# A change to a kernel

A Trainium2 kernel in raw Bass. Each change is traced through the code before it is run; then its result is given, and at the end why.

## The inputs

From the reference program:

~~~python
D_MODEL = 1024
BATCH = 1
SEQ = 512
DEPTH = 2
CONV_CH = D_MODEL // 2
CONV_WIDTH = 31
DIFF_HEADS = 4
DIFF_HEAD_DIM = (D_MODEL // 2) // DIFF_HEADS // 2
DIFF_QK = 2 * DIFF_HEADS * DIFF_HEAD_DIM
DIFF_V = DIFF_HEADS * 2 * DIFF_HEAD_DIM
ROPE_THETA = 500000.0
ROT_DIM = DIFF_HEAD_DIM // 4
GDN_HEADS = 4
GDN_HEAD_DIM = (D_MODEL // 2) // GDN_HEADS
GDN_W = GDN_HEADS * GDN_HEAD_DIM
GDN_CONV = 4
GDN_CHUNK = 64
FOX_HEADS = 4
FOX_HEAD_DIM = (D_MODEL // 2) // FOX_HEADS
FOX_W = FOX_HEADS * FOX_HEAD_DIM
Q_BLOCK = 128
D_FF = ((8 * D_MODEL + 3 * 256 - 1) // (3 * 256)) * 256
EVEN_IN = 2 * CONV_CH + 2 * DIFF_QK + DIFF_V
ODD_IN = 4 * GDN_W + 2 * GDN_HEADS + 3 * FOX_W + FOX_HEADS
MIX_W = CONV_CH + DIFF_V
kernel_name = 'hybrid_conformer_diffattn_gdn_fox'
~~~

The reference program's inputs, by name, type and shape:

~~~text
x: float32 [1, 512, 1024]
mix_norm_w: float32 [2, 1024]
ffn_norm_w: float32 [2, 1024]
final_norm_w: float32 [1024]
w_in_even: float32 [1, 1024, 2560]
conv_w: float32 [1, 31, 512]
conv_b: float32 [1, 512]
conv_ln_w: float32 [1, 512]
conv_ln_b: float32 [1, 512]
lambda_q1: float32 [1, 64]
lambda_k1: float32 [1, 64]
lambda_q2: float32 [1, 64]
lambda_k2: float32 [1, 64]
diff_subln_w: float32 [1, 128]
gdn_conv_w: float32 [1, 4, 1536]
w_in_odd: float32 [1, 1024, 3596]
gdn_a_log: float32 [1, 4]
gdn_dt_bias: float32 [1, 4]
gdn_norm_w: float32 [1, 128]
fox_forget_bias: float32 [1, 4]
w_out: float32 [2, 1024, 1024]
w_gate: float32 [2, 1024, 2816]
w_up: float32 [2, 1024, 2816]
w_down: float32 [2, 2816, 1024]
~~~

## The kernel

This version passes the check below. Parts that the changes do not touch are left out, as marked.

~~~python
import math
import numpy as np
import concourse.bass as bass
from concourse import mybir
P = 128
S = 512
D = 1024
NB = S // P
KD = D // P
FF = 2816
KF = FF // P
H = 4
TAPS, GTAPS = 31, 4
TILE = 1024
# ... lines 15 to 17 left out
T_GU0 = T_OUT0 + KD
T_DN0 = T_GU0 + 2 * KF
T_IN1 = T_DN0 + KF
T_OUT1 = T_IN1 + 29
T_GU1 = T_OUT1 + KD
T_DN1 = T_GU1 + 2 * KF
N_TILES = T_DN1 + KF
E_IN0 = 0
E_OUT0 = E_IN0 + 20
E_GU0 = E_OUT0 + KD
E_DN0 = E_GU0 + 2 * KF
E_IN1 = E_DN0 + KD
E_OUT1 = E_IN1 + 28
E_GU1 = E_OUT1 + KD
E_DN1 = E_GU1 + 2 * KF
HEAD_TILE = 4
RING = 4
# ... lines 35 to 41 stand in the diff
V_CONVB = V_CONVW + 4 * TAPS + 4
V_LNW = V_CONVB + 4
V_LNB = V_LNW + 4
V_SUBLN = V_LNB + 4
V_GCONV = V_SUBLN + 1
V_GNORM = V_GCONV + 12 * GTAPS
# ... lines 48 to 53 left out
GROUPS, SHIFTS, TAP_STEPS = 4, 4, 6
# ... lines 55 to 59 left out
UNROLLED = 28
# ... lines 61 to 78 left out
    return sum(len(gdn_made(engine, j)) for j in range(i % 2, i, 2)) + gdn_made(engine, i).index(name) + 1
# ... lines 80 to 91 left out
        kind = slot[0]
        last = SLOTS[n - 1] if n else ("q", 1)
        after = [[], [], [], []]
# ... lines 95 to 160 left out
def odd_streams():
# ... lines 162 to 169 left out
    gated = [item for a in range(NB) for item in (("gy", a), ("gy_lo", a))]
# ... lines 171 to 177 left out
def shape_constants():
# ... lines 179 to 189 left out
    const = np.concatenate(parts, axis=1).astype(np.float32)
    half = 8
    inv = (1.0 / (np.float32(500000.0) ** (np.arange(half, dtype=np.float32) / half))).astype(np.float32)
    ang = np.arange(S, dtype=np.float32)[:, None] * inv[None, :]
    cos, sin = np.cos(ang).astype(np.float32).T, np.sin(ang).astype(np.float32).T
    rc, rs, perm = np.ones((P, S)), np.zeros((P, S)), np.zeros((P, P))
    for p in range(P):
        q = p % 64
        if q < half:
            rc[p], rs[p], perm[p + half, p] = cos[q], -sin[q], 1.0
        elif q < 2 * half:
# ... lines 201 to 207 stand in the diff
    SC_FOX = float(DH) ** -0.5
    SC_DIFF = 0.125
    size = {f32: 4, f32r: 4, bf16: 2}
    def at(name, shape, dt, offset):
        t = nc.alloc_sbuf_tensor_at(name, [P] + list(shape), dt, offset=offset)
        return t, offset + (int(np.prod(shape)) * size[dt] + 31) // 32 * 32
    base = 16512
    xT, p = at("xT", [KD, S], f32, base)
    raw, p = at("raw", [RAW, TILE], f32, p)
    wring, p = at("wring", [RING, 2, TILE], f32r, p)
    at_H = p
    HH, p = at("HH", [KD, 2, S], f32r, p)
    consts, p = at("consts", [5 + len(LEVELS), P], f32, p)
    at_work = p
    hbuf, p = at("hbuf", [2, S], f32, p)
    sqb, p = at("sqb", [2, S], f32, p)
    squares, _ = at("squares", [4, S], f32, at_work)
    ssq, p = at("ssq", [S], f32, p)
# ... lines 226 to 228 left out
    at_A = p = (p + 2848 - at_H % 256 + 255) // 256 * 256 + at_H % 256
    AA, p = at("AA", [KF, 2, S], f32r, p)
    gbuf, p = at("gbuf", [2, S], f32, p)
    ubuf, p = at("ubuf", [2, S], f32, p)
# ... lines 233 to 236 left out
    rtok, q = at("rtok", [NB], f32, q)
    nst, q = at("nst", [NB], f32, q)
    lam, q = at("lam", [8], f32, q)
    lst, q = at("lst", [8], f32, q)
# ... lines 241 to 243 left out
    ost, q = at("ost", [2, 16], f32, q)
# ... lines 245 to 263 left out
    rope, q = at("rope", [2 * S + P], f32, q)
# ... lines 265 to 269 left out
    first_raw, _ = at("first_raw", [FIRST - RAW, TILE], f32, q)
# ... lines 271 to 280 left out
    cw, _ = at("cw", [4 * GROUPS * TAP_STEPS, 32], f32, at_A + 4 * 2 * S * 4)
# ... lines 282 to 291 left out
    y_low, _ = at("y_low", [H, S], f32r, at_M)
    y_high, _ = at("y_high", [H, S], f32r, at_M + H * S * 4)
# ... lines 294 to 296 left out
    fbuf, _ = at("fbuf", [2, S], f32, at_z)
    FT, _ = at("FT", [2, NB, P], f32, at_z + 2 * S * 4)
    zT, q = at("zT", [H, S], f32, q)
    last_fox, _ = at("last_fox", [2, S], f32r, q)
# ... lines 301 to 304 left out
    cin, _ = at("cin", [S + GTAPS - 1], f32, at_A)
    hrow, _ = at("hrow", [S], f32, at_z)
    rows, q = at("rows", [H, P], f32r, at_A + 3 * 2 * S * 4)
    pairs, q = at("pairs", [2, 4 * NB * H], f32r, q)
    pick, q = at("pick", [16], f32r, q)
    assert q <= at_A + 4 * 2 * S * 4
    q = at_A + 4 * 2 * S * 4
    G8, q = at("G8", [8, H, P], f32, q)
    assert q == at_M
# ... lines 314 to 320 stand in the diff
    lmask = {b: consts[:, 5 + n].bitcast(i32) for n, b in enumerate(LEVELS)}
    def over_heads(ap):
        return ap.unsqueeze(1).broadcast_to([P, H, P])
    def per_head(ap):
        return ap.unsqueeze(2).broadcast_to([P, H, P])
    def blk(b):
        return slice(b * P, (b + 1) * P)
# ... lines 328 to 331 left out
    def vcol(n):
        return vec[:, n:n + 1]
# ... lines 334 to 338 left out
    def sem(name):
        if name not in sems:
            sems[name] = nc.alloc_semaphore(name)
        return sems[name]
    def slot_round(t):
        return t // RING + 1
    def raw_count(t):
        return 16 * (t // RAW + 1 if t < RAW else t // RAW)
# ... lines 347 to 352 left out
    first_loaded = [sem(f"first_loaded{n}") for n in range(FIRST - RAW)]
    gdn_mm, gdn_act, gdn_dve, gdn_pool = [[sem(f"gdn{n}_{e}") for n in range(2)] for e in ("products", "act", "dve", "pool")]
    const_loaded, vec_loaded, rope_loaded, small_loaded = map(sem, ("const_loaded", "vec_loaded", "rope_loaded", "small_loaded"))
    raw_loaded = [sem(f"raw_loaded{n}") for n in range(RAW)]
    hi_ready = [sem(f"hi_ready{n}") for n in range(RING)]
    lo_ready = [sem(f"lo_ready{n}") for n in range(RING)]
    tile_used, evacuated = sem("tile_used"), sem("evacuated")
    feed_hi, feed_sq, ssq_done, h_ready = map(sem, ("feed_hi", "feed_sq", "ssq_done", "h_ready"))
    norm_sum, norm_ms, norm_sqrt, norm_tok, norm_bc, norm_rstd = map(
        sem, ("norm_sum", "norm_ms", "norm_sqrt", "norm_tok", "norm_bc", "norm_rstd"))
    y_ready = sem("y_ready")
    down_done = sem("down_done")
    out_done = sem("out_done")
    dchain = sem("dve_chain")
    UNITS = [(h, i) for h in range(H) for i in range(NB)]
    FINAL = 4
# ... lines 369 to 379 left out
    def _(sp):
        def load_x(part):
            n0, n1 = X_PART.index(part), KD - X_PART[::-1].index(part)
            sp.dma_start(xT[:, n0:n1], x_d[:, n0:n1]).then_inc(x_loaded[part], 16)
        sp.dma_start(vec[:], vec_d).then_inc(vec_loaded, 16)
        load_x(0)
        sp.dma_start(raw[:, 0, 0:S], w_d[0][:, 0:S]).then_inc(sem("half_loaded"), 16)
        load_x(1)
        sp.dma_start(raw[:, 0, S:TILE], w_d[0][:, S:TILE]).then_inc(raw_loaded[0], 16)
        load_x(2)
        sp.dma_start(raw[:, 1], w_d[1]).then_inc(raw_loaded[1], 16)
        load_x(3)
        sp.dma_start(first_raw[:, 0], w_d[2]).then_inc(first_loaded[0], 16)
        load_x(4)
        sp.dma_start(first_raw[:, 1], w_d[3]).then_inc(first_loaded[1], 16)
        sp.dma_start(consts[:, 0:3].rearrange("p a b -> p (a b)"), const_d[:, 0:3 * P]).then_inc(const_loaded, 16)
        sp.dma_start(rowv[0:1, :], row_d).then_inc(small_loaded, 16)
        def replicate(c):
            sp.wait_ge(sem("gated"), c + 1)
            if c == 2:
                sp.wait_ge(sem("conv_mm"), 1)
            elif c == 3:
                sp.wait_ge(tile_used, T_OUT0)
            dst = replicas[c]
            for sh in range(SHIFTS):
                for g in range(GROUPS if c < 2 else GROUPS // 2):
                    sp.dma_start(dst[32 * sh:32 * sh + 32, g], ub[c % 2][32 * g:32 * g + 32, sh:sh + REP]).then_inc(sem(f"replicated{c}"), 16)
        for t in range(FIRST, UNROLLED):
            sp.wait_ge(hi_ready[raw_before(t) % RING], slot_round(raw_before(t)))
            sp.wait_ge(lo_ready[raw_before(t) % RING], slot_round(raw_before(t)))
            sp.dma_start(raw[:, t % RAW], w_d[t]).then_inc(raw_loaded[t % RAW], 16)
            if t == FIRST + RAW - 1:
                sp.dma_start(rope[:], rope_d).then_inc(rope_loaded, 16)
# ... lines 413 to 419 stand in the diff
                sp.wait_ge(hi_ready[behind], done)
# ... lines 421 to 434 stand in the diff
        def lo(t):
            pool.wait_ge(hi_ready[t % RING], slot_round(t))
            if t >= RING:
                pool.wait_ge(tile_used, t - RING + 1)
            nc.gpsimd.tensor_tensor(wring[:, t % RING, 1], raw[:, t % RAW], wring[:, t % RING, 0].bitcast(f32),
                                    ALU.subtract).then_inc(lo_ready[t % RING], 1)
# ... lines 441 to 443 left out
        pool.wait_ge(evacuated, E_IN1)
        nc.gpsimd.memset(cin[:, 0:GTAPS - 1], 0.0).then_inc(sem("cin_zero"), 1)
        pool.wait_ge(sem("gdn_scalars"), 1)
        for kind, a in odd_order():
# ... lines 448 to 456 left out
    def _(act):
        def hi(t):
            if RAW <= t < FIRST:
                act.wait_ge(first_loaded[t - RAW], 16)
            else:
                act.wait_ge(raw_loaded[t % RAW], raw_count(t))
            if t >= RING:
                act.wait_ge(tile_used, t - RING + 1)
            nc.scalar.activation(wring[:, t % RING, 0], raw_tile(t), ACT.Copy).then_inc(hi_ready[t % RING], 1)
# ... lines 466 to 480 stand in the diff
            nc.scalar.activation(nst[:], nst[:], ACT.Sqrt).then_inc(norm_sqrt, 1)
        def ffn(s, tg, eg, last):
            g0 = KF * s
            with act.Fori(0, KF // 2) as r:
                for c in range(2):
                    done = r * 2 + (g0 + c + 1)
                    act.wait_ge(evacuated, r * RING + (eg + 2 * c + 1))
                    nc.scalar.activation(gbuf[:, c], gbuf[:, c], ACT.Silu).then_inc(sem("gate_silu"), 1)
                    for u in range(2):
                        j = 2 * c + u
                        t = tg + RING + j
                        if u:
                            act.wait_ge(sem("ffn_mul"), done)
                            nc.scalar.activation(AA[:, bass.ds(r * 2 + c, 1), 0].rearrange("p a b -> p (a b)"),
                                                 ubuf[:, c], ACT.Copy).then_inc(sem("ffn_hi"), 1)
                        act.wait_ge(raw_loaded[t % RAW], r * (16 * RING // RAW) + raw_count(t))
                        act.wait_ge(tile_used, r * RING + (t - RING + 1))
                        nc.scalar.activation(wring[:, t % RING, 0], raw[:, t % RAW], ACT.Copy).then_inc(hi_ready[t % RING], 1)
            td = tg + 2 * KF
            whole = KF // RING - (1 if last else 0)
            with act.Fori(0, whole) as r:
                for j in range(RING):
                    t = td + RING + j
                    act.wait_ge(raw_loaded[t % RAW], r * (16 * RING // RAW) + raw_count(t))
                    act.wait_ge(tile_used, r * RING + (t - RING + 1))
                    nc.scalar.activation(wring[:, t % RING, 0], raw[:, t % RAW], ACT.Copy).then_inc(hi_ready[t % RING], 1)
            for t in range(td + RING + whole * RING, td + KF + (0 if last else RING - LATE)):
                hi(t)
        act.wait_ge(sem("warm_zero"), 1)
        nc.scalar.activation(z8[:].rearrange("p a b -> p (a b)"), rstd[:, 0:8 * NB], ACT.Copy).then_inc(sem("warm_act"), 1)
        act.wait_ge(vec_loaded, 16)
        for n in range(KD):
            act.wait_ge(x_loaded[X_PART[n]], 16)
            feed_hi_(0, n)
            if n < 2:
                act.wait_ge(raw_loaded[0] if n else sem("half_loaded"), 16)
                ins = nc.scalar.activation(wring[:, 0, 0, n * S:(n + 1) * S], raw[:, 0, n * S:(n + 1) * S], ACT.Copy)
                ins.then_inc(hi_ready[0] if n else sem("first_hi"), 1)
# ... lines 519 to 523 left out
        def diff_exp(u):
            n = (u % NB + 1) * P
            for m in range(2):
# ... lines 527 to 529 left out
                nc.scalar.activation(pbuf[:, u % 2, m, 0:n], PS[:, 4 + 2 * (u % 2) + m, 0:n], ACT.Exp,
                                     bias=amax[:, u % 2, m:m + 1],
                                     accum_out=asum[:, u % 2, m:m + 1]).then_inc(sem("diff_exp"), 1)
        def weights_copy(u):
# ... lines 534 to 537 left out
            nc.scalar.activation(WT[:, u % 2, 0:i + 1], PS[:, DIFF_T, 0:(i + 1) * P].rearrange("p (j c) -> p j c", c=P),
                                 ACT.Copy).then_inc(sem("diff_wt"), 1)
        for kind, a in even_order():
            if kind == "qk" and a == (0, 0):
                act.wait_ge(sem("masks_loaded"), 16)
                nc.scalar.activation(mask16[:, 0], ident, ACT.Copy).then_inc(sem("mask16"), 1)
                nc.scalar.activation(mask16[:, 1], cmask, ACT.Copy).then_inc(sem("mask16"), 1)
# ... lines 545 to 560 left out
                act.wait_ge(sem("gated"), a + 1)
# ... lines 562 to 572 left out
            elif kind == "diff_v":
# ... lines 574 to 576 left out
                nc.scalar.activation(osq[:], PS[:, DIFF_V, 0:P], ACT.Square,
                                     accum_out=ost[:, 0, a:a + 1]).then_inc(sem("diff_osq"), 1)
# ... lines 579 to 584 left out
            elif kind == "conv_silu":
                act.wait_ge(sem("ln_scaled"), a + 1)
                nc.scalar.activation(ytmp[:, a], cacc[:, a], ACT.Silu, bias=vcol(V_LNB + a),
                                     scale=vcol(V_LNW + a)).then_inc(sem("y_tmp"), 1)
# ... lines 589 to 660 left out
        def gdn(i, k):
# ... lines 662 to 665 left out
            def product(step):
                act.wait_ge(gdn_mm[st], gdn_count("pe", i, step))
# ... lines 668 to 691 left out
            elif k == STEP_N:
                act.wait_ge(gdn_dve[st], gdn_count("dve", i, "ms"))
                nc.scalar.activation(ost[:, 0, 4 * i:4 * i + 4], ost[:, 0, 4 * i:4 * i + 4], ACT.Sqrt).then_inc(made, 1)
            elif k == STEP_B:
                product(k)
                nc.scalar.activation(qT[:, :, blk(i)], hd(Y), ACT.Copy, scale=vcol(V_GNORM)).then_inc(made, 1)
        def fox_columns(u):
            return (u % NB + 1) * P
        def fox_exp(u):
            n = fox_columns(u)
            act.wait_ge(sem("fox_max"), u + 1)
            nc.scalar.activation(fbuf[:, u % 2, 0:n], PS[:, u % 2, 0:n], ACT.Exp, bias=amax[:, 0, u % 2:u % 2 + 1],
                                 accum_out=asum[:, 0, u % 2:u % 2 + 1]).then_inc(sem("fox_exp"), 1)
        def fox_copy(u):
            n = fox_columns(u)
            act.wait_ge(sem("fox_t"), u + 1)
            nc.scalar.activation(FT[:, u % 2].rearrange("p j c -> p (j c)")[:, 0:n], PS[:, u % 2, 0:n], ACT.Copy).then_inc(sem("fox_wt"), 1)
        def fox_high(u):
            h, i = UNITS[u]
            act.wait_ge(sem("fox_pv"), u + 1)
            nc.scalar.activation(fox_out(h, 0)[:, blk(i)], PS[:, u % 2, 0:P], ACT.Copy).then_inc(sem("fox_hi"), 1)
        for kind, a in odd_order():
# ... lines 714 to 719 left out
            elif kind == "z_silu":
                act.wait_ge(evacuated, E_IN1 + 24 + a + 1)
                nc.scalar.activation(zT[:, a], zT[:, a], ACT.Silu).then_inc(sem("z_silu"), 1)
# ... lines 723 to 728 left out
            elif kind == "gy":
                act.wait_ge(sem("gy_ready"), a + 1)
                nc.scalar.activation(y_high[:, :, blk(a)], qT[:, :, blk(a)], ACT.Copy).then_inc(sem("y_hi"), 1)
        for n in range(KD):
            if n < 4:
                hi(T_OUT1 + RING + n)
            feed(3, n, E_OUT1)
            if n >= 4:
# ... lines 737 to 745 stand in the diff
        seq = [0]
        def link(ins):
            seq[0] += 1
            ins.then_inc(dchain, 1)
            dve.wait_ge(dchain, seq[0])
        def feed_lo(s, n):
            dve.wait_ge(feed_hi, KD * s + n + 1)
            V.scalar_tensor_tensor(HH[:, n, 1], xT[:, n], vcol(V_NORM + KD * s + n), HH[:, n, 0].bitcast(f32),
                                   ALU.mult, ALU.subtract).then_inc(h_ready, 1)
        def add_square(s, n):
            if n == 0:
                return
            dve.wait_ge(feed_sq, KD * s + n + 1)
            if n == 1:
                if s:
                    dve.wait_ge(norm_sum, s)
                V.tensor_tensor(ssq[:], squares[:, 0], squares[:, 1], ALU.add).then_inc(ssq_done, 1)
            else:
                dve.wait_ge(ssq_done, 7 * s + n - 1)
                V.tensor_tensor(ssq[:], ssq[:], squares[:, n % 4], ALU.add).then_inc(ssq_done, 1)
        def norm_rstd_tokens(s, sums):
            dve.wait_ge(norm_sum, s + 1)
            V.tensor_scalar(nst[:], sums, 1.0 / D, 1e-6, ALU.mult, ALU.add).then_inc(norm_ms, 1)
            dve.wait_ge(norm_sqrt, s + 1)
            V.reciprocal(rtok[:], nst[:]).then_inc(norm_tok, 1)
        def norm_copy(s, bank):
            dve.wait_ge(norm_bc, s + 1)
# ... lines 773 to 779 left out
        def residual(n, e, bank):
            V.tensor_tensor(xT[:, n], xT[:, n], PS[:, bank], ALU.add).then_inc(evacuated, 1)
            dve.wait_ge(evacuated, e + 1)
        def ffn(s, tg, eg, last):
            with dve.Fori(0, KF // 2) as r:
                for c in range(2):
                    cnt = r * 2 + (KF * s + c + 1)
                    for u, buf in enumerate((gbuf, ubuf)):
                        dve.wait_ge(tile_used, r * RING + (tg + 2 * c + u + 1))
                        V.tensor_tensor(buf[:, c], PS[:, 2 * c + u], rstd[:], ALU.mult).then_inc(evacuated, 1)
                    dve.wait_ge(evacuated, r * RING + (eg + 2 * c + 2))
                    for u in range(2):
                        j = 2 * c + u
                        t = tg + RING + j
                        if u == 0:
                            dve.wait_ge(sem("gate_silu"), cnt)
                            V.tensor_tensor(ubuf[:, c], gbuf[:, c], ubuf[:, c], ALU.mult).then_inc(sem("ffn_mul"), 1)
                        dve.wait_ge(hi_ready[t % RING], r + slot_round(t))
                        V.tensor_tensor(wring[:, t % RING, 1], raw[:, t % RAW], wring[:, t % RING, 0].bitcast(f32),
                                        ALU.subtract).then_inc(lo_ready[t % RING], 1)
                        if u == 0:
                            dve.wait_ge(sem("ffn_hi"), cnt)
                            V.tensor_tensor(AA[:, bass.ds(r * 2 + c, 1), 1].rearrange("p a b -> p (a b)"), ubuf[:, c],
                                            AA[:, bass.ds(r * 2 + c, 1), 0].rearrange("p a b -> p (a b)").bitcast(f32),
                                            ALU.subtract).then_inc(sem("ffn_lo"), 1)
            td = tg + 2 * KF
            whole = KF // RING - (1 if last else 0)
            with dve.Fori(0, whole) as r:
                for j in range(RING):
                    t = td + RING + j
                    dve.wait_ge(hi_ready[t % RING], r + slot_round(t))
                    V.tensor_tensor(wring[:, t % RING, 1], raw[:, t % RAW], wring[:, t % RING, 0].bitcast(f32),
                                    ALU.subtract).then_inc(lo_ready[t % RING], 1)
            for t in range(td + RING + whole * RING, td + KF + (0 if last else RING - LATE)):
                lo(t)
        def lo(t):
            dve.wait_ge(hi_ready[t % RING], slot_round(t))
            V.tensor_tensor(wring[:, t % RING, 1], raw_tile(t), wring[:, t % RING, 0].bitcast(f32),
                            ALU.subtract).then_inc(lo_ready[t % RING], 1)
        def down(s, td, e0):
            for n in range(KD):
                if n < KD - 1:
                    dve.wait_ge(down_done, (s // 2 - 1) * (KD - 1) + n + 1)
                else:
# ... lines 824 to 836 stand in the diff
                residual(n, e0 + n, (e0 + n) % 4)
                if n:
                    feed_lo(s, n - 1)
                    add_square(s, n - 1)
                    lo(t0 + RING + n - 1)
            feed_lo(s, KD - 1)
            add_square(s, KD - 1)
            lo(t0 + RING + KD - 1)
        dve.wait_ge(vec_loaded, 16)
        for n in range(KD):
            dve.wait_ge(x_loaded[X_PART[n]], 16)
            feed_lo(0, n)
            if n < 2:
                dve.wait_ge(hi_ready[0] if n else sem("first_hi"), 1)
# ... lines 851 to 860 left out
        def rope_finish(j):
# ... lines 862 to 865 left out
            V.tensor_tensor(sqb[:, j % 2], PS[:, QK_BANK[j]], rope[:, S:2 * S], ALU.mult).then_inc(sem("rope_sin"), 1)
            dve.wait_ge(sem("rope_sin"), j + 1)
            V.tensor_tensor(dst, dst, sqb[:, j % 2], ALU.add).then_inc(sem("qk_ready"), 1)
# ... lines 869 to 873 left out
        def diff_combine(u):
# ... lines 875 to 881 left out
            V.scalar_tensor_tensor(wbuf[:, u % 2, 0:n], pbuf[:, u % 2, 1, 0:n], arec[:, u % 2, 1:2],
                                   pbuf[:, u % 2, 0, 0:n], ALU.mult, ALU.add).then_inc(sem("diff_w"), 1)
# ... lines 884 to 892 left out
        for kind, a in even_order():
# ... lines 894 to 911 left out
                    dve.wait_ge(sem("gated"), {2: 1, 3: 1, 4: 2, 5: 2, 6: 3, 7: 3}[a])
# ... lines 913 to 923 left out
                    dve.wait_ge(sem("gated"), c)
# ... lines 925 to 932 left out
                V.tensor_tensor(ub[a % 2][:, PAD:PAD + S], hbuf[:, a % 2], sqb[:, a % 2], ALU.mult).then_inc(sem("gated"), 1)
# ... lines 934 to 944 left out
                    dve.wait_ge(sem("gated"), c + 1)
# ... lines 946 to 1079 left out
        def gdn(i, k):
# ... lines 1081 to 1083 left out
            eg, T = R, kbT
            mine = gdn_dve[st]
            def product(step):
                dve.wait_ge(gdn_mm[st], gdn_count("pe", i, step))
# ... lines 1088 to 1140 left out
            elif k == STEP_N:
# ... lines 1142 to 1147 left out
                V.tensor_tensor(qe, hd(X), per_head(ost[:, 1, some]), ALU.mult).then_inc(mine, 1)
# ... lines 1149 to 1160 left out
        def odd_evac(e):
            dve.wait_ge(tile_used, odd_tile(e) + 1)
            if e == 15:
                for c in range(NB):
                    V.tensor_scalar(vd[:, c], PS[:, c], rtok[:, c:c + 1], None, ALU.mult).then_inc(evacuated, 1)
            elif 16 <= e < 24:
                h, key = (e - 16) // 2, e % 2
                V.scalar_tensor_tensor((kd if key else qd)[:, h], PS[:, 2 + e % 2], 1.0 if key else SC_FOX, rstd[:], ALU.mult, ALU.mult).then_inc(evacuated, 1)
            elif e >= 24:
                dve.wait_ge(sem("fox_pv"), H * NB)
                V.tensor_tensor(zT[:, e - 24], PS[:, 2 + e % 2], rstd[:], ALU.mult).then_inc(evacuated, 1)
# ... lines 1172 to 1185 left out
        for kind, a in odd_order():
            if kind == "gdn":
                gdn(*a)
            elif kind == "evac":
                odd_evac(a)
                lo(odd_tile(a) + RING)
            else:
# ... lines 1193 to 1204 stand in the diff
            return nc.tensor.matmul(out, lhsT, rhs, start=start, stop=stop)
        def product(out, w, x, start, stop):
            mm(out, w[0], x[0], start, False)
            mm(out, w[0], x[1], False, False)
            return mm(out, w[1], x[0], False, stop)
        def wpair(slot, cols):
            return wring[:, slot, 0, cols], wring[:, slot, 1, cols]
        def arrived(t):
            pe.wait_ge(hi_ready[t % RING], slot_round(t))
            pe.wait_ge(lo_ready[t % RING], slot_round(t))
        def stationary(t, e, src, feed=None):
            arrived(t)
            if e >= 4:
                pe.wait_ge(evacuated, e - 3)
            for k in range(KD):
                if feed is not None:
                    pe.wait_ge(h_ready, feed + k + 1)
                last = product(PS[:, e % 4], wpair(t % RING, blk(k)), (src[:, k, 0], src[:, k, 1]), k == 0, k == KD - 1)
            last.then_inc(tile_used, 1)
        def moving(t0, j, e0):
            arrived(t0 + j)
            for m in range(2):
                k = 2 * j + m
                w = wpair((t0 + j) % RING, slice(m * S, (m + 1) * S))
                for b in range(NB):
                    if k == 0:
                        pe.wait_ge(evacuated, e0 + b - 3)
                    last = product(PS[:, (e0 + b) % 4], (HH[:, k, 0, blk(b)], HH[:, k, 1, blk(b)]), w, k == 0, k == KD - 1)
            last.then_inc(tile_used, 1)
        def token_sum(out, src, start=True, stop=True):
            return mm(out, src, ones[:, 0:1], start, stop)
        def spread(out, col):
            return mm(out, col.to_broadcast([P, P]), ident)
        def norm_stats(s, bank):
            pe.wait_ge(ssq_done, 7 * (s + 1))
            for b in range(NB):
                last = token_sum(PS[:, bank, b:b + 1], ssq[:, blk(b)])
            last.then_inc(norm_sum, 1)
        def norm_spread(s, bank):
            pe.wait_ge(norm_tok, s + 1)
            for b in range(NB):
                last = spread(PS[:, bank, blk(b)], rtok[:, b:b + 1])
            last.then_inc(norm_bc, 1)
# ... lines 1248 to 1289 left out
        for kind, a in even_order():
# ... lines 1291 to 1384 left out
            elif kind == "out_heads":
# ... lines 1386 to 1392 left out
                for k in range(k0, k1):
                    pe.wait_ge(y_ready, k + 1)
                    product(PS[:, n], wpair((T_OUT0 + n) % RING, blk((k + 4) % KD)), (AA[:, k, 0], AA[:, k, 1]), k == 0, False)
        for n, k in [(n, k) for k in (4, 5) for n in range(RING)] + [(n, k) for n in range(RING) for k in (6, 7)]:
            pe.wait_ge(y_ready, k + 1)
            last = product(PS[:, n], wpair((T_OUT0 + n) % RING, blk((k + 4) % KD)), (AA[:, k, 0], AA[:, k, 1]), False, k == KD - 1)
            if k == KD - 1:
                last.then_inc(tile_used, 1)
        for n in range(RING, KD):
            arrived(T_OUT0 + n)
            pe.wait_ge(evacuated, E_OUT0 + n - 3)
# ... lines 1404 to 1410 stand in the diff
                    norm_stats(norm, 7)
                if j == 1:
                    norm_spread(norm, 7)
            with pe.Fori(1, KF // 2) as r:
                for j in range(RING):
                    t = tg + j
                    slot = t % RING
                    pe.wait_ge(hi_ready[slot], r + slot_round(t))
                    pe.wait_ge(lo_ready[slot], r + slot_round(t))
                    pe.wait_ge(evacuated, r * RING + (eg + j - 3))
# ... lines 1421 to 1428 stand in the diff
                for n in range(KD):
                    last = product(PS[:, n], wpair((td + k) % RING, blk(n)), (AA[:, k, 0], AA[:, k, 1]), k == 0, False)
                last.then_inc(tile_used, 1)
            with pe.Fori(1, KF // RING) as r:
                for j in range(RING):
                    t = td + j
                    pe.wait_ge(hi_ready[t % RING], r + slot_round(t))
                    pe.wait_ge(lo_ready[t % RING], r + slot_round(t))
                    pe.wait_ge(sem("ffn_lo"), r * RING + (KF * s + j + 1))
                    a = [AA[:, bass.ds(r * RING + j, 1), m].rearrange("p a b -> p (a b)") for m in range(2)]
                    for n in range(KD):
                        last = product(PS[:, n], wpair(t % RING, blk(n)), a, False, False)
                    last.then_inc(tile_used, 1)
            rest = range(KF // RING * RING, KF)
            for k in rest:
                arrived(td + k)
            pe.wait_ge(sem("ffn_lo"), KF * (s + 1))
            for n in range(KD):
                for k in rest:
                    last = product(PS[:, n], wpair((td + k) % RING, blk(n)), (AA[:, k, 0], AA[:, k, 1]), False, k == KF - 1)
                    if n == KD - 1:
# ... lines 1450 to 1456 stand in the diff
                pe.wait_ge(sem("g_sums"), 1)
            elif m == 7:
                pe.wait_ge(sem("rows_ready"), 1)
            elif m >= 2:
                pe.wait_ge(sem("tok_ready"), m - 1)
            src = kT[:, m] if m < H else sqb[:, m % 2]
# ... lines 1463 to 1467 left out
        for k in range(KD):
            for e in range(2):
                if k == 0:
                    pe.wait_ge(evacuated, E_DN0 + e + 1)
                pe.wait_ge(h_ready, 2 * KD + k + 1)
                last = product(PS[:, e], wpair((T_IN1 + e) % RING, blk(k)), (HH[:, k, 0], HH[:, k, 1]), k == 0, k == KD - 1)
                if k == KD - 1:
                    last.then_inc(tile_used, 1)
# ... lines 1476 to 1478 left out
        for e in range(12):
            if e >= 2:
                stationary(odd_tile(e), E_IN1 + e, HH)
            if e == HEAD_TILE - 1:
# ... lines 1483 to 1485 left out
                last.then_inc(tile_used, 1)
# ... lines 1487 to 1619 left out
        for kind, a in odd_order():
# ... lines 1621 to 1639 left out
            elif kind == "out1":
                n, k = a
                if k == 0:
                    arrived(T_OUT1 + n)
                    if n >= 2:
                        pe.wait_ge(evacuated, E_OUT1 - 3 + n)
# ... lines 1646 to 1649 left out
        def head_out(n, start):
            for h in range(H):
                pe.wait_ge(y_ready, KD + NB)
                last = product(PS[:, n % 4], wpair((T_OUT1 + n) % RING, blk(h)), (y_high[:, h], y_low[:, h]), start and h == 0, h == H - 1)
            last.then_inc(tile_used, 1)
        for n in range(RING):
            head_out(n, False)
        for n in range(RING, KD):
            arrived(T_OUT1 + n)
            pe.wait_ge(evacuated, E_OUT1 + n - 3)
# ... lines 1660 to 1676 stand in the diff
           gdn_a_log, gdn_dt_bias, gdn_norm_w, fox_forget_bias, w_out, w_gate, w_up, w_down):
    import concourse.bacc as bacc
    from concourse.bass_utils import run_bass_kernel_spmd
    f = np.asarray
    def chunks(w):
        k, n = w.shape
        return w.reshape(k // P, P, n // P, P).transpose(2, 1, 0, 3).reshape(n // P, P, k // P * P)
    def movers(w):
        return w.reshape(4, 2, P, S).transpose(0, 2, 1, 3).reshape(4, P, 2 * S)
# ... lines 1686 to 1714 left out
    kind, block, head = np.arange(P) % 64 // 16, np.arange(P) % 16 // 4, np.arange(P) % 4
    place = np.arange(4)
    pick = [(kind == n)[:, None] * (block[:, None] == place) for n in (0, 2, 3)] + [-1.0 * (kind == 1)[:, None] * (head[:, None] == place)]
    pick = np.concatenate(pick, axis=1).astype(np.float32)
    split = np.where((kind == 1)[:, None], block[:, None] == place, head[:, None] == place).astype(np.float32)
    vecs = np.ascontiguousarray(np.concatenate(
        norms + [taps, direct, cols(f(conv_b)[0]), cols(f(conv_ln_w)[0]), cols(f(conv_ln_b)[0]),
                 cols(f(diff_subln_w)[0]), cols(f(gdn_conv_w)[0].T), cols(f(gdn_norm_w)[0]), lams, np.tile(np.eye(32, dtype=np.float32), (SHIFTS, 1)), pick, split], axis=1))
    assert vecs.shape == (P, N_VEC)
    row = np.concatenate([f(gdn_a_log)[0], f(gdn_dt_bias)[0], f(fox_forget_bias)[0]]).reshape(1, 12)
    xt = np.ascontiguousarray(f(x)[0].T.reshape(KD, P, S).transpose(1, 0, 2))
    const, rope = shape_constants()
# ... lines 1727 to 1736 stand in the diff
~~~

## The check

Each version is built for the chip and then run in the instruction-level simulator with its race detector on. The run must end, and the outputs must be finite and agree with the reference within bounds. A version can fail by a data race, a semaphore race, a deadlock, NaN or inf, wrong values, a read of memory that it has not written, or a refusal by the build. The simulator fills memory that was never written with NaN and refuses most reads of bytes that still belong to an earlier tile.

## Change 1, to the kernel above

~~~diff
--- before.py
+++ after.py
@@ -35,7 +35,8 @@
 RAW = 2
 FIRST = 4
 WARM = 3
-LAST_ADDED = 4
+TURNED = 18
+ROW_AFTER, RESIDUAL_AFTER = T_GU1 + 9, T_GU1 + 11
 LATE = KF % RING
 V_NORM = 0
 V_CONVW = 40
@@ -201,7 +202,7 @@
             rc[p], rs[p], perm[p - half, p] = cos[q - half], sin[q - half], 1.0
     rope = np.concatenate([rc, rs, perm], axis=1).astype(np.float32)
     return const, rope
-def build(nc, x_d, w_d, vec_d, row_d, const_d, rope_d, out_d):
+def build(nc, x_d, w_d, vec_d, row_d, const_d, rope_d, final_d, out_d):
     f32, f32r, i32, bf16 = mybir.dt.float32, mybir.dt.float32r, mybir.dt.int32, mybir.dt.bfloat16
     ALU, ACT, AX = mybir.AluOpType, mybir.ActivationFunctionType, mybir.AxisListType
     DH = 128
@@ -314,7 +315,11 @@
     G5, _ = at("G5", [5, H, P], f32, at_work)
     gbufs = [[G8[:, n] for n in range(6)], [G8[:, 6], G8[:, 7]] + [G5[:, n] for n in range(4)]]
     St_b = G5[:, 4]
-    outT, _ = at("outT", [KD, S], f32, at_H)
+    outT, _ = at("outT", [NB, 2, S], f32, at_H)
+    resid, _ = at("resid", [NB, 2, S], f32, base)
+    turned, _ = at("turned", [NB, KD, P], f32, at_A + TURNED * 2 * S * 4)
+    final_w, q = at("final_w", [2, S], f32, at_work)
+    unread, q = at("unread", [2, S], f32, q)
     PS = nc.alloc_psum_tensor("PS", [P, 8, S], f32)
     ident, cums, ones = consts[:, 0], consts[:, 1], consts[:, 2]
     cmask, dmask = consts[:, 3], consts[:, 4]
@@ -413,7 +418,8 @@
                 sp.dma_start(consts[:, 3:].rearrange("p a b -> p (a b)"), const_d[:, 3 * P:]).then_inc(sem("masks_loaded"), 16)
             if t in REPLICATE_AFTER:
                 replicate(REPLICATE_AFTER.index(t))
-        with sp.Fori(UNROLLED // RING, N_TILES // RING) as r:
+        loop_end = (T_GU1 + RING - 1) // RING
+        with sp.Fori(UNROLLED // RING, loop_end) as r:
             for j in range(RING):
                 behind = (j - RAW) % RING
                 done = r if j < RAW else r + 1
@@ -421,14 +427,29 @@
                 sp.wait_ge(lo_ready[behind], done)
                 src = w_d[bass.ds(r * RING + j, 1)].rearrange("a p c -> (a p) c")
                 sp.dma_start(raw[:, j % RAW], src).then_inc(raw_loaded[j % RAW], 16)
-        for t in range(N_TILES // RING * RING, N_TILES):
+        def residual_blocks(m):
+            a, b = m // 4, m % 4
+            if m == 0:
+                sp.wait_ge(sem("resid_turned"), KD)
+                sp.wait_ge(feed_sq, KD * FINAL)
+            to = resid[32 * b:32 * b + 32].rearrange("p t u (n x c) -> p (t u n) x c", x=4, c=32)
+            from_ = turned[32 * a:32 * a + 32].rearrange("p t n (x c) -> p (t n) x c", c=32)
+            sp.dma_start(to[:, :, a], from_[:, :, b]).then_inc(sem("resid_loaded"), 16)
+        for t in range(loop_end * RING, N_TILES):
             sp.wait_ge(hi_ready[(t - RAW) % RING], slot_round(t - RAW))
             sp.wait_ge(lo_ready[(t - RAW) % RING], slot_round(t - RAW))
             sp.dma_start(raw[:, t % RAW], w_d[t]).then_inc(raw_loaded[t % RAW], 16)
-        for n in range(KD):
-            sp.wait_ge(sem("out_ready"), n + 1)
-            sp.dma_start(out_d[:, n], outT[:, n]).then_inc(out_done, 16)
-        sp.wait_ge(out_done, 16 * KD)
+            if t == ROW_AFTER:
+                sp.wait_ge(ssq_done, 7 * FINAL)
+                sp.dma_start(final_w[:].rearrange("p a b -> p (a b)"), final_d).then_inc(sem("final_loaded"), 16)
+            if t >= RESIDUAL_AFTER and (t - RESIDUAL_AFTER) % 2 == 0 and (t - RESIDUAL_AFTER) // 2 < 16:
+                residual_blocks((t - RESIDUAL_AFTER) // 2)
+        for n in range(NB - 1):
+            sp.wait_ge(sem("out_ready"), 2 * n + 2)
+            sp.dma_start(out_d[n], outT[:, n].rearrange("p a b -> p (a b)")).then_inc(out_done, 16)
+        sp.wait_ge(sem("out_ready"), 2 * NB - 1)
+        sp.dma_start(out_d[NB - 1][:, S:D], outT[:, NB - 1, 1]).then_inc(out_done, 16)
+        sp.wait_ge(out_done, 16 * (NB + 1))
     @block.gpsimd
     def _(pool):
         nc.gpsimd.memset(rstd[:], 0.0).then_inc(sem("warm_zero"), 1)
@@ -466,15 +487,14 @@
         def feed_hi_(s, n):
             nc.scalar.activation(HH[:, n, 0], xT[:, n], ACT.Copy, scale=vcol(V_NORM + KD * s + n)).then_inc(feed_hi, 1)
         def feed_square(s, n):
-            if n >= 4 and (s < FINAL or n - 4 <= LAST_ADDED):
+            if n >= 4:
                 act.wait_ge(ssq_done, 7 * s + max(n - 4, 1))
             elif s:
                 act.wait_ge(ssq_done, 7 * s)
             nc.scalar.activation(squares[:, n % 4], xT[:, n], ACT.Square).then_inc(feed_sq, 1)
         def feed(s, n, e0):
             act.wait_ge(evacuated, e0 + n + 1)
-            if s < FINAL:
-                feed_hi_(s, n)
+            feed_hi_(s, n)
             feed_square(s, n)
         def norm_root(s):
             act.wait_ge(norm_ms, s + 1)
@@ -737,9 +757,17 @@
                 hi(T_OUT1 + RING + n)
         norm_root(3)
         ffn(1, T_GU1, E_GU1, True)
-        for n in range(KD):
-            feed(4, n, E_DN1)
-        norm_root(4)
+        for n in range(NB):
+            for u in range(2):
+                act.wait_ge(sem("final_x"), 2 * n + u + 1)
+                nc.scalar.activation(unread[:, u], resid[:, n, u], ACT.Square, accum_out=ost[:, 0, 2 * n + u:2 * n + u + 1]).then_inc(sem("final_sq"), 1)
+            act.wait_ge(sem("final_sq"), 2 * n + 2)
+            act.wait_ge(sem("final_ms"), n + 1)
+            nc.scalar.activation(lst[:, n:n + 1], ost[:, 0, 2 * n + 1:2 * n + 2], ACT.Sqrt, bias=nst[:, n:n + 1], scale=1.0 / D).then_inc(sem("final_root"), 1)
+        act.wait_ge(sem("final_rec"), NB)
+        nc.scalar.activation(outT[:, NB - 1, 0], outT[:, NB - 1, 0], ACT.Copy, scale=rtok[:, NB - 1:NB]).then_inc(sem("out_first"), 1)
+        act.wait_ge(sem("out_first"), 1)
+        nc.scalar.dma_start(out_d[NB - 1][:, 0:S], outT[:, NB - 1, 0]).then_inc(out_done, 16)
     @block.vector
     def _(dve):
         V = nc.vector
@@ -824,13 +852,10 @@
                     dve.wait_ge(tile_used, td + KF)
                 residual(n, e0 + n, n)
                 if n:
-                    if s < FINAL:
-                        feed_lo(s, n - 1)
-                    if s < FINAL or n - 1 <= LAST_ADDED:
-                        add_square(s, n - 1)
-            if s < FINAL:
-                feed_lo(s, KD - 1)
-                add_square(s, KD - 1)
+                    feed_lo(s, n - 1)
+                    add_square(s, n - 1)
+            feed_lo(s, KD - 1)
+            add_square(s, KD - 1)
         def out_proj(s, t0, e0):
             for n in range(KD):
                 dve.wait_ge(tile_used, t0 + n + 1)
@@ -1193,12 +1218,33 @@
                 rest(kind, a)
         out_proj(3, T_OUT1, E_OUT1)
         norm_finish(3, 7)
+        for n in range(KD):
+            V.transpose(turned[:, :, n], xT[:, n].rearrange("p (t c) -> p t c", c=P)).then_inc(sem("resid_turned"), 1)
         ffn(1, T_GU1, E_GU1, True)
-        down(4, T_DN1, E_DN1)
-        norm_rstd_tokens(4, PS[:, 0:NB, 0])
-        dve.wait_ge(norm_bc, FINAL + 1)
-        for n in range(KD):
-            V.scalar_tensor_tensor(outT[:, n], xT[:, n], vcol(V_NORM + KD * FINAL + n), PS[:, 4], ALU.mult, ALU.mult).then_inc(sem("out_ready"), 1)
+        dve.wait_ge(sem("resid_loaded"), 16 * 16)
+        dve.wait_ge(sem("final_loaded"), 16)
+        for n in range(NB):
+            def final_sum(u):
+                dve.wait_ge(sem("token_down"), 2 * n + u + 1)
+                V.tensor_tensor(resid[:, n, u], resid[:, n, u], PS[:, 2 * n + u], ALU.add).then_inc(sem("final_x"), 1)
+            final_sum(0)
+            dve.wait_ge(sem("final_sq"), 2 * n + 1)
+            V.tensor_scalar(nst[:, n:n + 1], ost[:, 0, 2 * n:2 * n + 1], 1.0 / D, 1e-6, ALU.mult, ALU.add).then_inc(sem("final_ms"), 1)
+            if n == NB - 1:
+                V.tensor_tensor(outT[:, n, 0], resid[:, n, 0], final_w[:, 0], ALU.mult)
+            final_sum(1)
+            if n == NB - 1:
+                dve.wait_ge(sem("final_x"), 2 * NB)
+                V.tensor_tensor(outT[:, n, 1], resid[:, n, 1], final_w[:, 1], ALU.mult).then_inc(sem("final_weighted"), 1)
+            dve.wait_ge(sem("final_root"), n + 1)
+            V.reciprocal(rtok[:, n:n + 1], lst[:, n:n + 1]).then_inc(sem("final_rec"), 1)
+            dve.wait_ge(sem("final_rec"), n + 1)
+            if n < NB - 1:
+                for u in range(2):
+                    V.scalar_tensor_tensor(outT[:, n, u], resid[:, n, u], rtok[:, n:n + 1], final_w[:, u], ALU.mult, ALU.mult).then_inc(sem("out_ready"), 1)
+            else:
+                dve.wait_ge(sem("final_weighted"), 1)
+                V.tensor_scalar(outT[:, n, 1], outT[:, n, 1], rtok[:, n:n + 1], None, ALU.mult).then_inc(sem("out_ready"), 1)
     @block.tensor
     def _(pe):
         def mm(out, lhsT, rhs, start=True, stop=True):
@@ -1404,7 +1450,7 @@
             for k in range(KD):
                 last = product(PS[:, n % 4], wpair((T_OUT0 + n) % RING, blk((k + 4) % KD)), (AA[:, k, 0], AA[:, k, 1]), k == 0, k == KD - 1)
             last.then_inc(tile_used, 1)
-        def ffn(s, tg, eg, norm):
+        def gate_up(s, tg, eg, norm):
             for j in range(RING):
                 stationary(tg + j, eg + j, HH, feed=KD * norm if j == 0 else None)
                 if j == 0:
@@ -1421,8 +1467,8 @@
                     for k in range(KD):
                         last = product(PS[:, j], wpair(slot, blk(k)), (HH[:, k, 0], HH[:, k, 1]), k == 0, k == KD - 1)
                     last.then_inc(tile_used, 1)
-            td = tg + 2 * KF
-            pe.wait_ge(evacuated, eg + 2 * KF)
+        def down(s, td):
+            pe.wait_ge(evacuated, E_GU0 + 2 * KF)
             for k in range(RING):
                 arrived(td + k)
                 pe.wait_ge(sem("ffn_lo"), KF * s + k + 1)
@@ -1450,7 +1496,8 @@
                         last.then_inc(tile_used, 1)
                 if n < KD - 1:
                     last.then_inc(down_done, 1)
-        ffn(0, T_GU0, E_GU0, 1)
+        gate_up(0, T_GU0, E_GU0, 1)
+        down(0, T_DN0)
         def tok_transpose(m):
             pe.wait_ge(sem("gsilu"), m + 5)
             if m == 6:
@@ -1660,17 +1707,26 @@
             for k in range(H):
                 product(PS[:, n % 4], wpair((T_OUT1 + n) % RING, blk((k + 4) % KD)), (fox_out(k, 0), fox_out(k, 1)), k == 0, False)
             head_out(n, False)
-        ffn(1, T_GU1, E_GU1, 3)
-        pe.wait_ge(ssq_done, 7 * FINAL + LAST_ADDED)
-        pe.wait_ge(evacuated, E_DN1 + 5)
-        for b in range(NB):
-            token_sum(PS[:, b, 0:1], ssq[:, blk(b)], True, False)
-        for n in range(LAST_ADDED + 1, KD):
-            pe.wait_ge(feed_sq, KD * FINAL + n + 1)
-            for b in range(NB):
-                last = token_sum(PS[:, b, 0:1], squares[:, n % 4, blk(b)], False, n == KD - 1)
-        last.then_inc(norm_sum, 1)
-        norm_spread(4, 4)
+        gate_up(1, T_GU1, E_GU1, 3)
+        def token_down(n, u, k):
+            return product(PS[:, 2 * n + u], (AA[:, k, 0, blk(n)], AA[:, k, 1, blk(n)]), wpair((T_DN1 + k) % RING, slice(u * S, (u + 1) * S)),
+                           k == 0, k == KF - 1)
+        pe.wait_ge(evacuated, E_GU1 + 2 * KF)
+        for k in range(KF - RING):
+            arrived(T_DN1 + k)
+            pe.wait_ge(sem("ffn_lo"), KF + k + 1)
+            for n in range(NB):
+                for u in range(2):
+                    last = token_down(n, u, k)
+            last.then_inc(tile_used, 1)
+        pe.wait_ge(sem("ffn_lo"), 2 * KF)
+        for n in range(NB):
+            for u in range(2):
+                for k in range(KF - RING, KF):
+                    if n + u == 0:
+                        arrived(T_DN1 + k)
+                    last = token_down(n, u, k)
+                last.then_inc(sem("token_down"), 1)
     block.__exit__(None, None, None)
 def kernel(x, mix_norm_w, ffn_norm_w, final_norm_w, w_in_even, conv_w, conv_b, conv_ln_w, conv_ln_b,
            lambda_q1, lambda_k1, lambda_q2, lambda_k2, diff_subln_w, gdn_conv_w, w_in_odd,
@@ -1727,10 +1783,10 @@
     nc = bacc.Bacc("TRN2", target_bir_lowering=False, num_devices=1)
     f32 = mybir.dt.float32
     arrays = {"x_t": xt, "w_stream": stream, "vectors": vecs, "row": row,
-              "shape_const": const, "rope_const": rope}
+              "shape_const": const, "rope_const": rope, "final_row": np.tile(f(final_norm_w).reshape(1, D), (P, 1))}
     args = [nc.dram_tensor(n, a.shape, f32, kind="ExternalInput").ap() for n, a in arrays.items()]
-    out = nc.dram_tensor("out_t", (P, KD, S), f32, kind="ExternalOutput").ap()
+    out = nc.dram_tensor("out_t", (NB, P, D), f32, kind="ExternalOutput").ap()
     build(nc, *args, out)
     r = run_bass_kernel_spmd(nc, [arrays], core_ids=[0])
     got = r.results[0]["out_t"]
-    return np.ascontiguousarray(got.transpose(2, 1, 0).reshape(1, S, D))
+    return np.ascontiguousarray(got.reshape(1, S, D))
~~~

### Trace

1. The diff in its order, effects only.
 - Constants: LAST_ADDED goes; TURNED = 18, ROW_AFTER = T_GU1 + 9 and RESIDUAL_AFTER = T_GU1 + 11 arrive.
 - `build` gains `final_d`.
 - Buffers: `outT` becomes [NB, 2, S] at at_H; `resid` lies at base (over xT), `turned` inside AA, `final_w` and `unread` at at_work.
 - SP: the loop ends at `loop_end`, later tiles are unrolled, and the final row, 16 residual block DMAs and row-major stores are added.
 - ACT: the feed guards go; a token-wise squares/root tail and one output DMA are added.
 - DVE: the guards go; eight transposes and a new tail are added.
 - PE: `ffn` splits into `gate_up` and `down`; `token_down` uses banks 0 to 7.
 - Host: final weight tiled over partitions, output (NB, P, D).

2. Tile stream on SP. Do the loop and the unrolled part join without a gap? The loop loads tiles up to `loop_end * RING - 1`, where loop_end = ceil(T_GU1 / 4), and the unrolled part starts at `loop_end * RING`. Each load waits for the split of tile t - 2, using `slot_round(t - RAW)`, the same rule as the loop's `done`. Every tile is loaded once.

3. The final row. `final_w` is 4096 bytes at at_work, which is squares 0 and 1; `unread` is squares 2 and 3. `sp.wait_ge(ssq_done, 7 * FINAL)` waits for 28 increments, seven for each of norms 0 to 3. The last add of norm 3 reads squares[3], and each earlier add is waited for by the next, so all square reads are over. ssq itself begins after those 8192 bytes. SP cannot block there: norm 3 needs no tile as late as T_GU1 + 9. DVE waits on `final_loaded`. Closed.

4. The residual's contents. V.transpose works on 32 x 32 blocks, as the Trainium skill's VectorE page states, so turned[32a+j, t, n, 32b+i] = xT[32a+i, n, 128t+32b+j]. The DMA for (a, b) takes partitions 32a and column block b to resid partitions 32b and feature block x = a. Both sides are [32, 32, 32], and (t u n) over 4·2·4 matches (t n) over 4·8. Feature index 512u + 128n' + 32a + i is right. For m = 0: a = 0, b = 0; m = 5: a = 1, b = 1; m = 15: a = 3, b = 3. All 16 blocks are covered. The skill states no dtype limit for this transpose.

5. Writing `resid` over xT. Is xT still read? `resid_turned` at KD means all transposes are done, and feed_lo reads precede them on DVE's FIFO, after a wait on feed_hi. `feed_sq` at KD * FINAL = 32 covers the ACT square reads. Residual sums are before the transposes on DVE with their own `evacuated` wait. Closed by the two waits in `if m == 0`.

6. Where `turned` lies. It has 4·8·128 floats = 16384 bytes at AA slot 18; an AA slot is 2·512·4 = 4096 bytes, so it covers AA slots 18, 19, 20 and 21. Its writes come after out_proj(3) and norm_finish(3), when the output projection is evacuated. But those slots belong to the gate/up result of the same ffn. Who stops the ffn from writing AA[18] before the residual DMAs have read `turned`?

7. The AA writers. ACT in `ffn` writes `AA[:, bass.ds(r * 2 + c, 1), 0]`. First trip r = 0: slots 0 and 1, harmless. Middle r = 5: slots 10 and 11. At r = 9, c = 0 the slot is 18; r = 10 gives 20 and 21. For r = 9, c = 0 the ACT order is: wait `evacuated`, Silu, (u = 0) wait `raw_loaded` for tile T_GU1 + 4 + 36 = T_GU1 + 40 and split it, (u = 1) wait `ffn_mul`, write AA[18, 0], then wait `raw_loaded` for T_GU1 + 41.

8. The readers. Block m is issued after the load of tile T_GU1 + 11 + 2m: m = 0 after T_GU1 + 11, m = 7 after T_GU1 + 25, m = 14 after T_GU1 + 39, m = 15 after T_GU1 + 41. Each signals only `resid_loaded`. The printed wait on it is `dve.wait_ge(sem("resid_loaded"), 16 * 16)`, after DVE's ffn has returned. ACT never waits on it.

9. Could another wait give the order by the way? Tile T_GU1 + 41's load needs only tile T_GU1 + 39 split. ACT's write of AA[18, 0] follows the load of T_GU1 + 40, which SP issued before m = 15. Even if DMAs of one queue completed in order, the wait for T_GU1 + 40 would cover blocks up to m = 14 and leave m = 15 open. The skill's DMA page says completion is not FIFO per issuing engine, so the earlier blocks are not covered either. `ffn_mul`, `gate_silu`, `evacuated` and `tile_used` come from DVE, ACT and PE, none of which waits on a residual block before that point.

10. Do the bytes overlap? AA[18, 0] is 512 floats on all partitions, which in `turned` is t = 0, n = 0 to 3. Block m = 15 reads partitions 96 to 127, all t and n, columns 96 to 127. For t = 0, n = 0 to 3 those floats lie in AA[18, 0]. So a DMA read and an ACT write of the same bytes have no order. The DVE write of AA[18, 1] (t = 0, n = 4 to 7) waits on `ffn_hi`, which adds nothing about the DMA. By likely timing the read comes first, since about two tiles of matmul separate the two, but no semaphore says so.

11. PE tail, briefly. tile_used reaches T_DN1 + 18 from k = 0 to 17; hi of the last tile T_DN1 + 21 asks for T_DN1 + 18. No hang. Banks 0 to 3 are free by `evacuated` E_GU1 + 44; bank 7 of norm 3 is read by DVE earlier on its queue.

12. Final tail. Sqrt takes sum1/D with bias sum0/D + 1e-6, which is right. `out_ready` reaches 2·3 + 1 = 7 = 2·NB - 1, and out_done 3 + 1 + 1 = 5 DMAs = NB + 1. outT over HH is written only after `token_down`, so PE is done with HH. The in-place ACT scale of outT[3, 0] follows `final_rec` NB, later on DVE's FIFO than its producer. Closed.

13. Weighing. Counts, layout and tail hold. The one fault found is the read of `turned` by the residual DMAs against the ffn's writes of AA[18] and up, with block 15 open under any reading of queue order. Values would probably still agree, so the likely first report is the unordered access pair in the race detector. Doubt remains over how strictly the detector treats DMA reads. The forecast is a data race.

Verdict before the run: it fails with a data race (chance of passing: 17 in 100).

### Result

The version failed with a data race.

~~~text
RaceCondition: Single-core race (core 0)
WRITE(AA_60) without proper synchronization with prior op READ(turned_126) that updates resid_loaded to 256, but this WRITE only waited on resid_loaded >= 240. The prior op is SDMA packets on HWDGE queue of SP (qSPDynamicHW) engines 0,1,2,3,4,5,6,7,8,9,10,11,12,13,14,15 (#248 on engine 0).
Prior Instruction I-460 :  SP DMACopy out=[dt.float32@resid_125_set+393312:[[4096, 32], [128, 32], [1, 32]]] in=[dt.float32@turned_126_set+393312:[[4096, 32], [128, 32], [1, 32]]] queue=qSPDynamicHW mode=Copy oob_is_err=True cce_op=AluOpType.bypass single_packet=False ant_dge_precooked=False  update:S[resid_loaded]+=16
Current Instruction I-1620 : ACT Activation out=[dt.float32r@AA_60_set:R[Activation_tmp_1618][[22528, 128], [1, 512]]] in=[dt.float32@ubuf_62_set:[[1024, 128], [1, 512]], 0, 1, 0] func=ActivationFunctionType.Copy  update:S[ffn_hi]++1
~~~

## Trying a fix

Steps 8 to 10 found this. The unordered `READ(turned_126)` takes `resid_loaded` to 256, so it is block 15, issued after tile T_GU1 + 41; ACT's copy into `AA_60` has only 240, blocks 0 to 14, behind it through the load of T_GU1 + 40.

~~~diff
--- before.py
+++ after.py
@@ -37,5 +37,5 @@
 WARM = 3
 TURNED = 18
-ROW_AFTER, RESIDUAL_AFTER = T_GU1 + 9, T_GU1 + 11
+ROW_AFTER, RESIDUAL_AFTER = T_GU1 + 9, T_GU1 + 9
 LATE = KF % RING
 V_NORM = 0
@@ -445,4 +445,6 @@
             if t >= RESIDUAL_AFTER and (t - RESIDUAL_AFTER) % 2 == 0 and (t - RESIDUAL_AFTER) // 2 < 16:
                 residual_blocks((t - RESIDUAL_AFTER) // 2)
+            if t == RESIDUAL_AFTER + 30:
+                sp.wait_ge(sem("resid_loaded"), 16 * 16)
         for n in range(NB - 1):
             sp.wait_ge(sem("out_ready"), 2 * n + 2)
~~~

Block 15 now follows T_GU1 + 39, and SP waits for all 256 before it loads T_GU1 + 40, which ACT awaits before writing AA[18]. No deadlock is expected: the blocks need only the transposes and feed_sq 32, both before the ffn whose splits let T_GU1 + 9 load. The final tail has not yet been run, so a second fault there is the main risk. Chance of passing: 82 in 100.

The patched version passed the check.

The run confirms that all sixteen block reads are now ordered before slot 18 is written; the patched version was not run on a chip. This cures the fault: SP issues block 15 before the load of T_GU1 + 40 and waits for it. Given up is the overlap of that load with outstanding residual DMAs. By ring order the move alone might suffice, but neither hunk ran alone.

## Why change 1 failed

By ring order, a later DMA's landed tile vouches for reads issued before it in the same rings, not for a read issued behind it: within one ring, a later packet's write comes after an earlier packet's read. ACT's waits on `raw_loaded` can therefore cover only blocks queued ahead of the tile awaited; a block behind it needs another wait, or a place ahead of that load in the same rings.

Before the change these lines needed no such order: the residual stayed in `xT`, and no residual DMA read the AA slots that the ffn fills.

A chip could be harmed too: by the code nothing orders block 15's read before the overwrite, so a late DMA would copy gate/up values into the residual. How likely that is was not run.

The trace in hindsight. The cause was reached, in steps 7 to 10.

Step 9 has a false statement: "so the earlier blocks are not covered either". The check counts blocks 0 to 14 as covered. The block DMAs and the load of T_GU1 + 40 each have an outermost dimension that 16 divides, so each spans all 16 engines of SP's queue, and in each ring the load's write comes after the earlier blocks' reads. The DMA page's warning is about completion, and its example is a later DMA on fewer engines; here it is enough that the earlier reads are over.

The result settles step 13's doubt: the detector does count a DMA's read against a later engine write. The patched version's pass bears out steps 11 and 12, which closed the PE and final tails.

To carry over. When a change lays a scratch buffer read by DMAs over slots that a later loop fills, find the first trip that writes those slots and check that its waits, directly or through another engine, reach the DMAs' full count, or a load that is queued behind the last of them and writes in every ring they use. A wait on a load issued before the last DMA leaves that DMA open.
